# A change to a kernel

A Trainium2 kernel in raw Bass. Each change is traced through the code before it is run; then its result is given, and at the end why.

## The inputs

From the reference program:

~~~python
D_MODEL = 1024
BATCH = 1
SEQ = 512
DEPTH = 2
GRID_W = 64
CTX_LEN = 256
FOUR_GROUPS = 4
FOUR_GC = D_MODEL // 8
FOUR_WIDTH = FOUR_GROUPS * FOUR_GC
NA_HEADS = 8
NA_HEAD_DIM = D_MODEL // 16
NA_WIDTH = NA_HEADS * NA_HEAD_DIM
NA_WIN_ROWS = 8
NA_WIN_COLS = 16
POOL_SIZES = (2, 4, 8, 16)
POOL_GC = D_MODEL // len(POOL_SIZES)
MLP_HIDDEN = 4 * D_MODEL
N_MOD = 6
RMS_EPS = 1e-6
N_EVEN = (DEPTH + 1) // 2
N_ODD = DEPTH // 2
DEPTH_2 = 1
ATTN_HEAD_DIM = 64
ATTN_Q_HEADS = 16
ATTN_KV_HEADS = 2
ATTN_GROUP = ATTN_Q_HEADS // ATTN_KV_HEADS
ATTN_WIDTH = ATTN_Q_HEADS * ATTN_HEAD_DIM
ATTN_KV_WIDTH = ATTN_KV_HEADS * ATTN_HEAD_DIM
WINDOW = 128
ATTN_BLOCK = 128
HGRN_EXPAND = 128
HGRN_HEADS = D_MODEL // HGRN_EXPAND
HGRN_K = HGRN_EXPAND
HGRN_V = D_MODEL // HGRN_HEADS
HGRN_KEY_WIDTH = HGRN_HEADS * HGRN_K
HGRN_WIDTH = HGRN_HEADS * HGRN_V
CHUNK = 64
FFN_HIDDEN = -(-(8 * D_MODEL) // (3 * 256)) * 256
EPS = 1e-6
NEG_INF = -1e30
IN_WIDTH = sum(IN_SPLITS)
def setup_inputs(seed=0):
    out = dict(first_inputs(seed))
    for name, value in second_inputs(seed + 1).items():
        if name != "x":
            out[name + "_2"] = value
    return out
def setup_inputs(seed=0):
    import zlib
    import numpy as np
    out = dict(_drawn_inputs(seed))
    spreads = {}
    factors = {'norm1_g': 5.946,
     'q_norm_g': 8.0,
     'k_norm_g': 8.0,
     'rpb': 8.0,
     'norm_mix_g_2': 4.952,
     'b_in_2': 8.0,
     'attn_sinks_2': 58.927,
     'hgrn_lb_logits_2': 8.0,
     'hgrn_norm_g_2': 8.0,
     'norm_ffn_g_2': 3.247}
    for name, (base, spread) in spreads.items():
        noise = np.random.default_rng([zlib.crc32(name.encode()), seed]).standard_normal(out[name].shape)
        drawn = base * np.exp(spread * noise) if base else spread * noise
        out[name] = __import__('jax').numpy.asarray(drawn.astype(out[name].dtype))
    for name, factor in factors.items():
        out[name] = (out[name] * factor).astype(out[name].dtype)
    return out
~~~

## The kernel

This version passes the check below. Parts that the changes do not touch are left out, as marked.

~~~python
from contextlib import ExitStack
import numpy as np
import concourse.bass as bass
from concourse import mybir
F32 = mybir.dt.float32
F32R = mybir.dt.float32r
ALU = mybir.AluOpType
ACT = mybir.ActivationFunctionType
AX_X = mybir.AxisListType.X
P = 128
D = 1024
KC = D // P
S = 512
# ... lines 14 to 18 left out
KB = 1024
# ... lines 20 to 25 left out
FG = 4
RAW = 4
PLAN = [("v", 2), ("k", 2), ("q", 2), ("f", 2), ("wout", 4), ("mlp0", 32), ("pool", 4), ("mlp1", 32),
# ... lines 29 to 32 left out
    _at += _n
BLOCKS = _at
NORM = {"x": 0, "ctx": 1, "mlp0": 2, "pool": 3, "mlp1": 4, "mix2": 5, "ffn": 6, "final": 7}
H_FROM = {"mlp0": FIRST["wout"], "pool": FIRST["mlp0"] + 28, "mix2": FIRST["mlp1"] + 28,
          "ffn": FIRST["wout2"], "final": FIRST["ffn"] + 30}
# ... lines 38 to 44 stand in the diff
HG_HEADS = 8
def build_program(nc, t):
    es = ExitStack()
    with es:
        def sem(name):
            return es.enter_context(nc.semaphore(name))
        base = 16512
        def at(name, shape, dt, offset):
            return nc.alloc_sbuf_tensor_at(name, shape, dt, offset=base + offset)
        o = 0
        h = at("h", [P, KC, S], F32, o); o += 16 * KB
        uh = at("uh", [P, KC, S], F32R, o); o += 16 * KB
        ul = at("ul", [P, KC, S], F32R, o); o += 16 * KB
# ... lines 58 to 63 left out
        A = o
        o += 92 * KB
        con = at("con", [P, C_END + 3], F32, o); o += 1568
        vec = at("vec", [P, V_END + 5], F32, o); o += 640
        bmod = at("bmod", [P, 96], F32, o); o += 384
        modc = at("modc", [P, 96], F32, o); o += 384
# ... lines 70 to 75 left out
        rc = at("rc", [P, 2, 4], F32, o); o += 32
# ... lines 77 to 92 left out
        w4 = at("w4", [P, FG, P], F32, A + 61 * KB)
# ... lines 94 to 97 left out
        ff = at("ff", [P, FG, 2, S // 2], F32, A + 72 * KB)
        sc = at("sc", [P, 3, 2, S], F32, A + 68 * KB)
        pT = at("pT", [P, 2, 2, S], F32, A + 80 * KB)
        sq = at("sq", [P, 2, S], F32, A + 80 * KB)
        tt = at("tt", [P, 2, S], F32, A + 84 * KB)
        ysb = at("ysb", [P, 2, 4, P], F32, A + 80 * KB)
        cw = at("cw", [P, FG, 2 * P], F32, A + 84 * KB)
        sqs0 = at("sqs0", [P, S], F32, A + 88 * KB)
# ... lines 106 to 111 stand in the diff
        ml = at("ml", [P, KC, S], F32R, A + 48 * KB)
        rsb = at("rsb", [P, S], F32, A + 78 * KB)
        ccol = at("ccol", [P, 2], F32, A + 77 * KB)
        r1 = at("r1", [P, 2, S], F32, A + 64 * KB)
        v1 = at("v1", [P, 2, S], F32, A + 68 * KB)
        band = at("band", [P, 3, FG, 144], F32, A)
        zt = at("zt", [P, FG, 4, BC], F32, A + 16 * KB)
# ... lines 119 to 162 left out
        macc, mcol_full, mcol_used = sem("macc"), sem("mcol_full"), sem("mcol_used")
# ... lines 164 to 166 left out
        sq_summed, sq_ready, sq_added, sum_full, root_ready, rstd_ready, rms_full = (
            sem("sq_summed"), sem("sq_ready"), sem("sq_added"), sem("sum_full"), sem("root_ready"), sem("rstd_ready"), sem("rms_full"))
        t_ready, uhi_ready, ulo_ready = sem("t_ready"), sem("uhi_ready"), sem("ulo_ready")
        gain_ready = sem("gain_ready")
# ... lines 171 to 183 left out
        pt_full, pt_copied, o_full, o_hi, o_lo = sem("pt_full"), sem("pt_copied"), sem("o_full"), sem("o_hi"), sem("o_lo")
# ... lines 185 to 209 left out
        ident = con[:, C_ID:C_ID + P]
        ones_h = con[:, C_ONH:C_ONH + P]
        ones_v = con[:, C_ONV:C_ONV + P]
        sel = con[:, C_SEL:C_SEL + 2]
        one_col = con[:, C_ONE:C_ONE + 1]
        eps_col = con[:, C_EPS:C_EPS + 1]
# ... lines 216 to 218 left out
        def mod(layer, j, k):
            return modc[:, 48 * layer + 8 * j + k:48 * layer + 8 * j + k + 1]
# ... lines 221 to 252 left out
        def added(name):
            return 6 * (NORM[name] - 2 - (NORM[name] > NORM["mlp1"]))
        def norm_sqs(name):
            return sqs0 if name == "ctx" else sqs1
        def norm_banks(name):
            return bank[6], bank[7]
# ... lines 259 to 262 left out
        def mod_bank(p):
            return bank[0] if MOD_EARLY <= 2 * p < MOD_MID else bank[7]
        def mod_part(m):
            if MOD_EARLY <= m < MOD_MID:
# ... lines 267 to 270 left out
        def plain_gain(name, k):
# ... lines 272 to 274 left out
            return vec[:, c:c + 1]
        def h_wait(eng, name, k):
# ... lines 277 to 282 left out
            if name == "mlp1":
# ... lines 284 to 302 left out
        def _(sp):
# ... lines 304 to 308 left out
            def load_mod(m, q=0, per=0):
                if m < 2 and not per:
                    sp.wait_ge(mod0_full, 8)
                else:
                    mod_summed(sp, m - 2, q, per)
                if m == MOD_EARLY:
                    wait_block(sp, 7)
                sp.dma_start(mod_part(m), t["w_modr"][count(m, q, per)]).then_inc(mraw_full[m % 2], 16)
            sp.dma_start(craw[:], t["c_cols"]).then_inc(c_in, 16)
            sp.dma_start(con[:, 0:C_END], t["consts"]).then_inc(const_in, 16)
            sp.dma_start(vec[:, 0:V_END], t["vecs"]).then_inc(const_in, 16)
# ... lines 320 to 331 left out
            for b in range(8):
                if 4 <= b + 2 <= 8:
                    load(b + 2, t["w_in"][b + 2] if b < 6 else t["w_out"][0])
                if 2 * b < MOD_EARLY:
                    load_mod(2 * b)
                    load_mod(2 * b + 1)
# ... lines 338 to 345 left out
                if b == 5:
# ... lines 347 to 349 left out
                    mod_summed(sp, MOD_EARLY - 1)
# ... lines 351 to 355 left out
            for m in range(MOD_EARLY, MOD_MID):
                load_mod(m)
            sp.wait_ge(y_full, FG)
# ... lines 359 to 362 left out
            for m in range(MOD_MID, MOD0):
                load_mod(m)
            m0 = FIRST["mlp0"]
            with sp.Fori(0, 4) as q:
                for j in range(8):
# ... lines 368 to 375 stand in the diff
                if g == 0:
                    wait_block(sp, FIRST["pool"] - 1)
                    sp.dma_start(band[:], t["band"]).then_inc(band_in, 16)
            b0 = FIRST["mlp1"]
# ... lines 380 to 414 left out
        def _(act):
# ... lines 416 to 431 left out
            def squares(name, src, ks, n=S):
                i = NORM[name]
                for k in ks:
# ... lines 435 to 437 left out
                    elif i:
                        act.wait_ge(sum_full, i)
                    act.activation(sq[:, k % 2, 0:n], src[:, k, :], ACT.Square).then_inc(sq_ready, 1)
            def plain_highs(name, ks):
                for k in ks:
# ... lines 443 to 445 left out
                    act.activation(plain(name)[0][:, k, :], h[:, k, :], ACT.Identity, scale=plain_gain(name, k)).then_inc(xhi_ready, 1)
            def statistics(name, ks):
                for k in ks:
                    squares(name, h, (k,))
                    if name in EARLY:
                        plain_highs(name, (k,))
# ... lines 452 to 458 stand in the diff
                    if beside is not None and k in (2, 3):
                        split(beside, part=k - 2)
                    if between is not None and k == 6:
                        between()
# ... lines 463 to 467 left out
                    else:
                        ins = act.activation(hi[:, k, :], tt[:, k % 2, 0:n], ACT.Identity, bias=shift(k))
# ... lines 470 to 473 left out
            for k in range(KC):
                h_wait(act, "x", k)
                act.activation(sqx[:, k, :], h[:, k, :], ACT.Square).then_inc(sq_ready, 1)
# ... lines 477 to 481 left out
            def squares_ctx(ks):
                for k in ks:
                    h_wait(act, "ctx", k)
                    act.activation(sqc[:, k, :], ctxT[:, k, :], ACT.Square).then_inc(sq_ready, 1)
            rows_out(0)
            for k in range(KC):
                act.wait_ge(t_ready, k + 1)
                act.activation(uh[:, k, :], tt[:, k % 2, :], ACT.Identity, bias=mx[:, k, 0, 0:1]).then_inc(uhi_ready, 1)
# ... lines 490 to 499 left out
            def hn_square(i):
# ... lines 501 to 503 left out
                act.activation(sq[:, i % 2], hn_place(i)[0], ACT.Square).then_inc(hsq_ready, 1)
            def hn_root(i):
# ... lines 506 to 508 left out
                if HN[i][0] == "q":
                    act.activation(tt[:, i % 2], bank[6][:], ACT.Sqrt, bias=epsq_col, scale=float(DH)).then_inc(hroot_ready, 1)
                else:
                    act.activation(tt[:, i % 2], bank[6][:], ACT.Sqrt, bias=eps_col).then_inc(hroot_ready, 1)
            for b in range(8):
# ... lines 514 to 521 left out
                for half in range(2):
# ... lines 523 to 530 left out
                        act.wait_ge(bank_full[bi], used(b) + 1)
                        act.activation(vnat[:, 2 * half:2 * half + 2, BC * b:BC * b + BC],
                                       bank[bi][:].rearrange("p (a n) -> p a n", a=2), ACT.Copy).then_inc(bank_free[bi], 1)
                    if b >= 6:
                        act.wait_ge(bank_full[bi], used(b) + 1)
# ... lines 536 to 546 stand in the diff
                for e in range(2):
                    x = sc[:, i % 3, e, :]
                    act.wait_ge(smax, 2 * i + e + 1)
                    act.activation(x, x, ACT.Exp, scale=-1.0, bias=stat[:, 3 + 10 * (i % 2), e:e + 1],
                                   accum_out=stat[:, 7 + 10 * (i % 2), e:e + 1]).then_inc(p_exp, 1)
# ... lines 552 to 557 left out
            def o_high(hp):
                act.wait_ge(o_full, 4 * hp + 4)
                if hp == 0:
                    mod_summed(act, MOD_MID - 1)
                act.activation(uh[:, 4 + hp, :].rearrange("p (r w c) -> p w r c", r=ROWS, c=QC),
# ... lines 563 to 579 left out
            def mlp(layer, after):
                b0 = FIRST[f"mlp{layer}"]
                def group(q, last=False, first=False):
                    for j in range(8):
                        for half in range(2 if j < 4 else 0):
                            bi, m = bank_of(b0 + j, half), 2 * j + half
                            if first and j == 0:
# ... lines 587 to 589 left out
                                act.activation(r1[:, m % 2], tt[:, half], ACT.Relu, bias=ccol[:, half:half + 1]).then_inc(first_done, 1)
# ... lines 591 to 596 left out
                        if last and j >= 4:
                            if j < 7 or after not in EARLY:
                                statistics(after, (2 * (j - 4), 2 * (j - 4) + 1))
                            else:
                                statistics(after, (6,))
                                split(b0 + 33)
                                statistics(after, (7,))
# ... lines 604 to 608 left out
                root(after)
                if layer == 0:
                    split(b0 + 33)
            highs("mlp0", lambda k: mod(0, 3, k), uh)
# ... lines 613 to 620 left out
            highs("pool", lambda k: mod(1, 0, k), uh, between=lambda: pool_out(0))
            for g in range(1, FG):
                pool_out(g)
            for k in range(KC):
                h_wait(act, "mlp1", k)
                act.wait_ge(sum_full, NORM["mlp1"]) if k < 2 else act.wait_ge(sq_summed, k - 1)
                act.activation(sq[:, k % 2], h[:, k, :], ACT.Square).then_inc(sq_ready, 1)
            root("mlp1")
            highs("mlp1", lambda k: mod(1, 3, k), uh)
            mlp(1, "mix2")
            highs("mix2", None, uh)
# ... lines 632 to 634 left out
            for j in range(5):
                for half in range(2 if j < 4 else 1):
                    bi = bank_of(b0 + j, half)
                    out, col = (aqT[:, 2 * j + half, :], V_BQ + 2 * j + half) if j < 4 else (akT[:], V_BK)
                    if j == 0:
                        act.wait_ge(bank_free[bi], used(b0) + 1)
                        act.activation(out, tt[:, half], ACT.Identity, bias=vec[:, col:col + 1]).then_inc(first_done, 1)
                        continue
                    act.wait_ge(bank_full[bi], used(b0 + j) + 1)
                    act.activation(out, bank[bi][:], ACT.Identity, bias=vec[:, col:col + 1]).then_inc(bank_free[bi], 1)
                if j:
                    split(b0 + j + 2)
            def exp2(i):
# ... lines 648 to 651 left out
                for e in range(2):
                    act.wait_ge(smax2, 2 * i + e + 1)
                    act.activation(pn2[:, i % 2, e, 0:w + 1], sc2[:, i % 2, e, 0:w + 1], ACT.Exp, scale=-1.0, bias=stat[:, 3 + 10 * (i % 2), e:e + 1],
# ... lines 655 to 682 left out
            def gate_b(g):
                b = FIRST["gb"] + g
                for half in range(2):
                    bi, m = bank_of(b, half), 2 * g + half
                    act.wait_ge(bank_full[bi], used(b) + 1)
                    act.activation(GB_GATE[g][:, half], bank[bi][:], ACT.Sigmoid, bias=vec[:, V_BGB + m:V_BGB + m + 1]).then_inc(bank_free[bi], 1)
            def head_exps(n):
                act.wait_ge(diff_ready, 2 * n + 1)
                act.activation(ex[:, 1], ex[:, 0], ACT.Exp, scale=-1.0).then_inc(ex_done, 1)
# ... lines 692 to 698 left out
            def head_gate(n):
# ... lines 700 to 703 left out
                act.activation(hg[:, n % 2], bank[bank_of(b, half)][:], ACT.Sigmoid, bias=vec[:, V_BHG + n:V_BHG + n + 1]).then_inc(bank_free[bank_of(b, half)], 1)
            def head_q(n):
# ... lines 706 to 709 left out
                act.activation(sgm[:], bank[bank_of(b, 0)][:], ACT.Sigmoid, bias=vec[:, V_BHQ + n:V_BHQ + n + 1]).then_inc(q_sig, 1)
# ... lines 711 to 715 left out
            def head_f(n):
# ... lines 717 to 721 left out
                act.activation(lf[:], bank[bi][:], ACT.Sigmoid, bias=vec[:, V_BHF + n:V_BHF + n + 1]).then_inc(f_sig, 1)
                if n >= 2:
                    act.wait_ge(kr_done, n - 1)
                act.activation(hk[:, n % 2], bank[bi][:], ACT.Sigmoid, bias=lbs[:, 2, n:n + 1], scale=-1.0).then_inc(bank_free[bi], 1)
# ... lines 726 to 733 left out
            def head_root(n):
# ... lines 735 to 737 left out
                act.activation(ort[:], bank[4][:], ACT.Sqrt, bias=eps_col).then_inc(oroot_ready, 1)
# ... lines 739 to 774 left out
            for k in range(KC):
# ... lines 776 to 778 left out
                act.activation(uh[:, k, :], merged[:, k, :], ACT.Copy).then_inc(m_hi, 1)
# ... lines 780 to 787 left out
            highs("ffn", None, uh)
# ... lines 789 to 811 left out
        def _(pool):
# ... lines 813 to 818 left out
            def add_squares(name, ks, n=S):
                i, sqs = NORM[name], norm_sqs(name)
                for k in ks:
                    if k == 0:
                        continue
                    pool.wait_ge(sq_ready, 8 * i + k + 1)
                    if k == 1:
                        if i:
                            pool.wait_ge(sum_full, i)
                        pool.tensor_tensor(sqs[:, 0:n], sq[:, 0, 0:n], sq[:, 1, 0:n], ALU.add).then_inc(sq_added, 1)
                    else:
                        pool.wait_ge(sq_added, added(name) + k - 1)
                        pool.tensor_tensor(sqs[:, 0:n], sqs[:, 0:n], sq[:, k % 2, 0:n], ALU.add).then_inc(sq_added, 1)
            split(0)
            split(1)
            for k in range(1, KC):
                pool.wait_ge(sq_ready, KC + k + 1)
# ... lines 836 to 874 left out
            def mlp(layer, after):
                def group(q, last=False):
                    for j in range(8):
                        split(FIRST[f"mlp{layer}"] + j + 1, q, 8)
                        if last and j > 4:
                            add_squares(after, (2 * (j - 5), 2 * (j - 5) + 1))
# ... lines 881 to 883 left out
                add_squares(after, (6,))
# ... lines 885 to 909 left out
        def _(pe):
# ... lines 911 to 914 left out
            def product(b, xh, xl, q=0, per=0, nk=KC, ready=None, after=None):
                pe.wait_ge(split_lo, count(b, q, per) + 1)
                order = [(k, half) for k in range(nk) for half in range(2)] if ready else [(k, half) for half in range(2) for k in range(nk)]
                for k, half in order:
                    bi = bank_of(b, half)
                    if k == 0 and (per or b >= 2):
                        pe.wait_ge(bank_free[bi], used(b, q, per))
                    if ready and not half:
                        ready(k)
                    w = slice(P * half, P * half + P)
                    last = passes(bank[bi][:], wh[:, b % 2, k, w], wl[:, b % 2, k, w], xh[:, k, :], xl[:, k, :], k == 0, k == nk - 1)
                    if k == nk - 1:
                        last.then_inc(bank_full[bi], 1)
                        if after:
                            after(half)
            def normed(name):
                return lambda k: pe.wait_ge(ulo_ready, 8 * NORM[name] + k + 1)
            def product_by_token(b, first=0, nk=KC, ready=None):
                pe.wait_ge(split_lo, b + 1)
                for half in range(2):
# ... lines 935 to 937 left out
                    for a in range(2):
                        tok = slice(P * (2 * half + a), P * (2 * half + a) + P)
                        for k in range(nk):
                            if ready and half == 0 and a == 0:
                                ready(first + k)
                            last = passes(bank[bi][:, BC * a:BC * a + BC], uh[:, first + k, tok], ul[:, first + k, tok], wh[:, b % 2, k, :], wl[:, b % 2, k, :], k == 0, k == nk - 1)
                    last.then_inc(bank_full[bi], 1)
# ... lines 945 to 959 stand in the diff
                        pe.matmul(sums_[:, a:a + 1], norm_sqs(name)[:, P * a:P * a + P], ones_v[:, 0:1], start=(a == 0), stop=False, skip_group_check=True)
                    pe.wait_ge(sq_ready, 8 * i + 8)
                    for a in range(n // P):
                        last = pe.matmul(sums_[:, a:a + 1], sq[:, 1, P * a:P * a + P], ones_v[:, 0:1], start=False, stop=(a == n // P - 1), skip_group_check=True)
                last.then_inc(sum_full, 1)
            def norm_spread(name, n=S):
# ... lines 966 to 972 stand in the diff
                if name not in ("x", "ctx"):
                    keep_clock(2)
                norm_spread(name, n)
                if name not in ("x", "ctx"):
                    keep_clock(8)
            def first_product(name, b):
                def ready(k):
# ... lines 980 to 984 left out
                product(b, *plain(name), ready=ready)
            def mod_columns(p, q=0, per=0):
                if per or p:
                    pe.wait_ge(mcol_used, p + per // 2 * q if per else p)
                mod_summed(pe, 2 * p + 1, q, per)
                for a in range(4):
                    last = pe.matmul(mod_bank(p)[:, a:a + 1], acc[:, p % 2, P * a:P * a + P], one_col, start=True, stop=True)
                last.then_inc(mcol_full, 1)
            pe.wait_ge(const_in, 48)
            pe.wait_ge(csil_ready, 1)
            def sum_x():
                pe.wait_ge(x_added, KC - 1)
                for a in range(S // P):
                    last = pe.matmul(bank[6][:, a:a + 1], sqx[:, KC - 1, P * a:P * a + P], ones_v[:, 0:1], start=(a == 0), stop=(a == S // P - 1), skip_group_check=True)
                last.then_inc(sum_full, 1)
            def sum_ctx():
                pe.wait_ge(c_added, KC - 1)
                for a in range(L // P):
                    last = pe.matmul(bank[6][:, a:a + 1], sqc[:, KC - 1, P * a:P * a + P], ones_v[:, 0:1], start=(a == 0), stop=(a == L // P - 1), skip_group_check=True)
# ... lines 1004 to 1017 left out
            def chunk_products(b, k):
# ... lines 1019 to 1021 left out
                for half in range(2):
                    bi = bank_of(b, half)
                    for a in range(2):
                        tok = slice(P * (2 * half + a), P * (2 * half + a) + P)
                        out, wh_, wl_ = bank[bi][:, BC * a:BC * a + BC], wh[:, b, k, :], wl[:, b, k, :]
                        pe.matmul(out, uh[:, k, tok], wh_, start=(k == 0 and a == 0), stop=False, skip_group_check=True)
                        pe.matmul(out, uh[:, k, tok], wl_, start=False, stop=False, skip_group_check=True)
                        last = pe.matmul(out, ul[:, k, tok], wh_, start=False, stop=(k == KC - 1 and a == 1), skip_group_check=True)
                    if k == KC - 1:
                        last.then_inc(bank_full[bi], 1)
            def head_sum(i):
# ... lines 1033 to 1035 left out
                pe.matmul(bank[6][:], ones_h, sq[:, i % 2], start=True, stop=True).then_inc(hsum_full, 1)
# ... lines 1037 to 1067 left out
            def beside(b):
                def after(half):
                    if (b, half) in HN_AFTER:
                        head_sum(HN_AFTER[b, half])
                    if (b, half) in MOD_AT:
                        mod_columns(MOD_AT[b, half])
                return after
# ... lines 1075 to 1080 left out
            mod_columns(0)
            for b in range(2, 8):
# ... lines 1083 to 1091 left out
                product(b, uh, ul, after=beside(b))
            pe.wait_ge(w4_in, 32)
            pe.wait_ge(ctx_free, 4)
            for g in range(FG):
# ... lines 1096 to 1099 left out
            def fourier_y(g):
                if g == 0:
# ... lines 1102 to 1105 left out
                    pe.wait_ge(mcol_used, MOD_EARLY // 2)
# ... lines 1107 to 1126 left out
            fourier_y(0)
            for g in range(FG):
                if g < FG - 1:
                    fourier_y(g + 1)
# ... lines 1131 to 1137 stand in the diff
                if i == 0:
                    pe.wait_ge(four_lo, 4)
                    for n in range(len(HN)):
                        hn_wait_done(pe, n)
                elif i == 1:
                    pe.wait_ge(mcol_used, MOD_MID // 2)
# ... lines 1144 to 1154 left out
            def turn(i):
                if i == 0:
                    pe.wait_ge(y_ready, FG)
                for e in range(2):
# ... lines 1159 to 1161 left out
                    for c in range(4):
                        last = pe.transpose(bank[6 + e][:, P * c:P * c + P], sc[:, i % 3, e, P * c:P * c + P], ident)
                    last.then_inc(pt_full, 1)
            def values(i):
# ... lines 1166 to 1168 left out
                if w == 0 and hp >= 2:
                    pe.wait_ge(o_lo, hp - 1)
# ... lines 1171 to 1187 left out
                for half in range(2):
                    for k in range(KC):
                        last = pe.matmul(bank[4][:, half:half + 1], raw[:, b % RAW, k, P * half:P * half + P], mod(0, 3, k), start=(k == 0), stop=(k == KC - 1))
                last.then_inc(ccol_full, 1)
# ... lines 1192 to 1200 stand in the diff
                    for j in range(8):
                        if first and j == 0:
                            first_product("mlp0", b0)
                        elif j < 4:
                            product(b0 + j, uh, ul, q, 8, ready=normed(f"mlp{layer}") if j == (1 if first else 0) else None)
                        else:
                            product(b0 + j, ah, al, q, 8,
                                    ready=(lambda k: pe.wait_ge(a_lo, SQ0 + 32 * layer + k + 1 + 8 * q)) if j == 4 else None)
                        if layer == 0 and j in ((2, 4, 6) if first else (1, 3, 5)):
                            mod_columns(MOD0 // 2 + (j - 1) // 2, q, 6)
# ... lines 1211 to 1217 left out
            for g in range(FG):
                product_by_token(b0 + g, first=2 * g, nk=2, ready=normed("pool"))
            pe.wait_ge(band_in, 16)
            for m in range(KC):
# ... lines 1222 to 1229 left out
                for i in range(4):
                    lo, hi = max(0, P * i - 8), min(S, P * i + P + 8)
                    kind = 0 if i == 0 else 2 if i == 3 else 1
                    r = lo - (P * i - 8)
# ... lines 1234 to 1239 stand in the diff
            first_product("mix2", b0)
            for j in range(1, 4):
                product(b0 + j, uh, ul, ready=normed("mix2") if j == 1 else None)
            def half_and_half(b, first_by_token, q=0, per=0):
                pe.wait_ge(split_lo, count(b, q, per) + 1)
                for half in range(2):
# ... lines 1246 to 1248 left out
                    if half == (0 if first_by_token else 1):
                        for a in range(4):
                            tok = slice(P * a, P * a + P)
                            for k in range(KC):
                                last = passes(bank[bi][:, P * a:P * a + P], uh[:, k, tok], ul[:, k, tok], wh[:, b % 2, k, w], wl[:, b % 2, k, w], k == 0, k == KC - 1)
                    else:
                        for k in range(KC):
                            last = passes(bank[bi][:], wh[:, b % 2, k, w], wl[:, b % 2, k, w], uh[:, k, :], ul[:, k, :], k == 0, k == KC - 1)
# ... lines 1257 to 1272 left out
            def turn2(i):
# ... lines 1274 to 1276 left out
                for e in range(2):
                    for a in range(keys2(ITEMS2[i][1]) // P):
                        last = pe.transpose(bank[6][:, 2 * P * e + P * a:2 * P * e + P * a + P], pn2[:, i % 2, e, P * a:P * a + P], ident)
# ... lines 1280 to 1290 left out
            def gate_part(i):
# ... lines 1292 to 1299 left out
                for k in (2 * (i % 4), 2 * (i % 4) + 1):
                    last = passes(bank[7][:], wh[:, b % 2, k, w], wl[:, b % 2, k, w], uh[:, k, :], ul[:, k, :], k == 0, k == KC - 1)
# ... lines 1302 to 1313 left out
            for j in range(4, 8):
                product(FIRST["ga"] + j, ah, al, ready=(lambda k: pe.wait_ge(o2_lo, k + 1)) if j == 4 else None)
            def attend(n):
# ... lines 1317 to 1329 left out
                for a in range(4):
                    last = pe.transpose(bank[4][:, P * a:P * a + P], ex[:, 3, P * a:P * a + P], ident)
# ... lines 1332 to 1352 left out
            def out_sum(n):
                pe.wait_ge(osq_ready, n + 1)
                pe.matmul(bank[4][:], ones_v, osq[:], start=True, stop=True).then_inc(osum_full, 1)
            def unit(b, half):
# ... lines 1357 to 1359 left out
                if b < FIRST["gb"] and (b - FIRST["hgrn"]) % 4 == 1:
                    for a in range(2):
                        tok = slice(P * (2 * half + a), P * (2 * half + a) + P)
                        for k in range(KC):
                            last = passes(bank[bi][:, BC * a:BC * a + BC], uh[:, k, tok], ul[:, k, tok], wh[:, b % 2, k, :], wl[:, b % 2, k, :], k == 0, k == KC - 1)
                else:
                    w = slice(P * half, P * half + P)
                    for k in range(KC):
                        last = passes(bank[bi][:], wh[:, b % 2, k, w], wl[:, b % 2, k, w], uh[:, k, :], ul[:, k, :], k == 0, k == KC - 1)
# ... lines 1369 to 1383 left out
            for j in range(2, 8):
                if j < 4:
                    product(FIRST["gb"] + j, uh, ul)
                else:
                    product(FIRST["gb"] + j, ah, al, ready=(lambda k: pe.wait_ge(y_lo, k + 1)) if j == 4 else None)
            for j in range(4):
                product(FIRST["wout2"] + j, uh, ul, ready=(lambda k: pe.wait_ge(m_lo, k + 1)) if j == 0 else None)
            b0 = FIRST["ffn"]
            first_product("ffn", b0)
            for q in range(2):
                for j in range(1 - q, 12):
                    if j < 8:
                        product(b0 + 12 * q + j, uh, ul, ready=normed("ffn") if not q and j == 1 else None)
                    else:
                        product(b0 + 12 * q + j, ah, al, ready=(lambda k: pe.wait_ge(z_lo, k + 1 + 8 * q)) if j == 8 else None)
            for j in range(10):
                if j < 6:
                    product(b0 + 24 + j, uh, ul)
                else:
                    product(b0 + 24 + j, ah, al, nk=6, ready=(lambda k: pe.wait_ge(z_lo, 16 + k + 1)) if j == 6 else None)
            normalise("final")
        @block.vector
        def _(dve):
            def norm_factor(name, n=S):
                i, c = NORM[name], n // P
# ... lines 1409 to 1415 stand in the diff
                dve.tensor_tensor(mx[:, u], bank[4 + u % 2][:, 2 * P:2 * P + 4].rearrange("p (e a) -> p e a", a=2), b.to_broadcast([P, 2, 2]), ALU.add).then_inc(mod0_ready, 1)
                dve.wait_ge(mod0_ready, u + 1)
                out = gm[:, 0:2, :].rearrange("p a k -> p (a k)")[:, 2 * u:2 * u + 2]
                dve.scalar_tensor_tensor(out, mx[:, u, 1], 1.0, vec[:, V_G1 + u:V_G1 + u + 1].to_broadcast([P, 2]), ALU.add, ALU.mult).then_inc(gx_ready, 1)
                dve.wait_ge(gx_ready, u + 1)
            def norm(name, src, gain, shift, hi, lo, n=S):
                i, rms = NORM[name], norm_banks(name)[1]
                dve.wait_ge(rms_full, i + 1)
                def scaled(k):
                    if k >= 2:
                        dve.wait_ge(ulo_ready, 8 * i + k - 1)
                    dve.scalar_tensor_tensor(tt[:, k % 2, 0:n], src[:, k, :], gain(k), rms[:, 0:n], ALU.mult, ALU.mult).then_inc(t_ready, 1)
# ... lines 1428 to 1441 left out
                for k in range(KC + 1):
                    if k < KC:
                        scaled(k)
                    if k == 0 and name in EARLY:
                        dve.tensor_copy(rsb[:], rms[:]).then_inc(rsb_ready, 1)
# ... lines 1447 to 1453 left out
            def first_scale(name, b):
                for half in range(2):
                    bi = bank_of(b, half)
                    dve.wait_ge(bank_full[bi], used(b) + 1)
                    if half == 0:
                        dve.wait_ge(rsb_ready, EARLY[name] + 1)
                        dve.wait_ge(ulo_ready, 8 * NORM[name] + 8)
                    dve.tensor_tensor(tt[:, half], bank[bi][:], rsb[:], ALU.mult).then_inc(bank_free[bi], 1)
            def gain_of(n, scale, g):
                dve.scalar_tensor_tensor(gm[:, n, :], scale, 1.0, g, ALU.add, ALU.mult).then_inc(gain_ready, 1)
                dve.wait_ge(gain_ready, n - 1)
            def mod_sum(m, q=0, per=0):
                n, p = (4 * m + 4 * per * q, m // 2 + per // 2 * q) if per else (4 * m, m // 2)
                a, part, k0 = acc[:, m // 2 % 2], mod_part(m), 4 * (m % 2)
                dve.wait_ge(mraw_full[m % 2], 16 * (m // 2 + 1) + 8 * per * q if per else 16 * (m // 2 + 1))
                if m % 2 == 0:
                    if per and m == MOD0:
                        dve.wait_ge(mcol_full, p)
                    elif m >= 4:
                        dve.wait_ge(mcol_full, p - 1)
                    dve.tensor_scalar(a, part[:, 0], csil[:, 0, 0:1], None, ALU.mult).then_inc(macc, 1)
                for k in range(1 - m % 2, 4):
                    dve.wait_ge(macc, n + k)
                    dve.scalar_tensor_tensor(a, part[:, k], csil[:, k0 + k, 0:1], a, ALU.mult, ALU.add).then_inc(macc, 1)
            def mod_store(p, q=0, per=0):
                dve.wait_ge(mcol_full, p + 1 + per // 2 * q if per else p + 1)
                c = 16 + 4 * p
                if per:
                    c = c + 2 * per * q
                    out, b = modc[:, bass.ds(c, 4)], bmod[:, bass.ds(c, 4)]
                else:
                    out, b = modc[:, c:c + 4], bmod[:, c:c + 4]
                dve.tensor_tensor(out, mod_bank(p)[:, 0:4], b, ALU.add).then_inc(mcol_used, 1)
# ... lines 1487 to 1491 left out
            for k in range(1, KC):
                dve.wait_ge(sq_ready, k + 1)
# ... lines 1494 to 1498 left out
            norm("x", h, lambda k: gain_x(k, 0), lambda k: mx[:, k, 0, 0:1], uh, ul)
            norm_factor("ctx", L)
            norm("ctx", ctxT, lambda k: gain_x(k, 1), lambda k: mx[:, k, 0, 1:2], uch, ucl, L)
            def hn_scale(i):
                src, free, out = hn_place(i)
                dve.wait_ge(hroot_ready, i + 1)
                dve.reciprocal(tt[:, i % 2], tt[:, i % 2]).then_inc(hrstd_ready, 1)
                dve.wait_ge(hrstd_ready, i + 1)
                if HN[i][0] != "q":
                    dve.scalar_tensor_tensor(out, src, vec[:, V_KG:V_KG + 1], tt[:, i % 2], ALU.mult, ALU.mult).then_inc(free, 1)
                    return
                for w in range(QT):
                    last = dve.scalar_tensor_tensor(out[:, P * w:P * w + P].rearrange("p (r c) -> p r c", c=QC), by_column(src, QC * w, QC),
                                                    vec[:, V_QG:V_QG + 1], by_column(tt[:, i % 2], QC * w, QC), ALU.mult, ALU.mult)
                last.then_inc(free, 1)
            for p in range(3):
                mod_sum(2 * p)
                mod_sum(2 * p + 1)
                if p:
                    mod_store(p - 1)
            for b in range(3, 8):
                for half in (-1, 0, 1):
                    if (b, half) in HN_AFTER:
                        hn_scale(HN_AFTER[b, half])
                    if (b, half) == (3, 0):
                        mod_store(2)
            for a in range(2):
                dve.wait_ge(cw_full, a + 1)
                dve.tensor_copy(cw[:, 2 * a:2 * a + 2, :].rearrange("p a n -> p (a n)"), bank[4 + a][:]).then_inc(cw_ready, 1)
            mod_sum(MOD_EARLY)
            mod_sum(MOD_EARLY + 1)
# ... lines 1530 to 1539 stand in the diff
                if i >= 3:
                    dve.wait_ge(pt_full, 2 * (i - 2))
                else:
                    dve.wait_ge(four_full, 4)
                for e in range(2):
# ... lines 1545 to 1547 left out
            def normalise(i):
                dve.wait_ge(p_exp, 2 * i + 2)
                dve.reciprocal(stat[:, 9 + 10 * (i % 2), :], stat[:, 7 + 10 * (i % 2), :]).then_inc(p_recip, 1)
# ... lines 1551 to 1554 left out
            def o_low(hp):
                dve.wait_ge(o_hi, hp + 1)
                for w in range(QT):
                    out = by_column(ul[:, 4 + hp, :], QC * w, QC)
                    src = bank[2 + hp % 2][:, P * w:P * w + P].rearrange("p (r c) -> p r c", c=QC)
                    last = dve.tensor_tensor(out, src, by_column(f32(uh[:, 4 + hp, :]), QC * w, QC), ALU.subtract)
                last.then_inc(o_lo, 1)
# ... lines 1562 to 1569 left out
            def add_to_h(b, m, gate, q=0, per=0):
                bi = bank_of(b, m % 2)
                dve.wait_ge(bank_full[bi], used(b, q, per) + 1)
                if gate is None:
                    ins = dve.tensor_tensor(h[:, m, :], bank[bi][:], h[:, m, :], ALU.add)
                else:
                    ins = dve.scalar_tensor_tensor(h[:, m, :], bank[bi][:], gate, h[:, m, :], ALU.mult, ALU.add)
# ... lines 1577 to 1583 stand in the diff
                    dve.tensor_copy(ccol[:], bank[4][:, 0:2]).then_inc(ccol_ready, 1)
                for half in range(2):
                    add_to_h(b, 2 * (b - 8) + half, mod(0, 2, 2 * (b - 8) + half), 0)
# ... lines 1587 to 1596 stand in the diff
                b0, n0 = FIRST[f"mlp{layer}"], 32 * layer
                def group(q, last=False, first=False):
                    for j in range(8):
                        if first and j == 0:
                            first_scale("mlp0", b0)
                        if layer == 0 and j < 6:
                            mod_sum(MOD0 + j, q, 6)
# ... lines 1604 to 1620 left out
                        if layer == 0 and j in ((2, 4, 6) if first else (1, 3, 5)):
                            mod_store(MOD0 // 2 + (j - 1) // 2, q, 6)
# ... lines 1623 to 1632 left out
            norm("mlp0", h, lambda k: gm[:, 2, k:k + 1], lambda k: mod(0, 3, k), uh, ul)
# ... lines 1634 to 1636 left out
            gain_of(3, modc[:, 56:64], vec[:, V_G1 + 8:V_G1 + 16])
            gain_of(4, modc[:, 80:88], vec[:, V_G2 + 8:V_G2 + 16])
            dve.tensor_tensor(gm[:, 5, :], modc[:, 64:72], vec[:, V_PS:V_PS + 8], ALU.mult).then_inc(gain_ready, 1)
            norm_factor("pool")
            norm("pool", h, lambda k: gm[:, 3, k:k + 1], lambda k: mod(1, 0, k), uh, ul)
# ... lines 1642 to 1645 left out
            norm_factor("mlp1")
            norm("mlp1", h, lambda k: gm[:, 4, k:k + 1], lambda k: mod(1, 3, k), uh, ul)
            mlp(1)
            dve.tensor_tensor(lbs[:, 0, :], vec[:, V_LB:V_LB + 8], vec[:, V_LB + 8:V_LB + 16], ALU.subtract).then_inc(lb_ready, 1)
            dve.tensor_scalar(lbs[:, 2, :], vec[:, V_BHF:V_BHF + 8], -1.0, None, ALU.mult).then_inc(lb_ready, 0 + 1)
            norm_factor("mix2")
            norm("mix2", h, lambda k: vec[:, V_MIX + k:V_MIX + k + 1], None, uh, ul)
# ... lines 1653 to 1658 left out
            dve.tensor_tensor(av[:], bank[bank_of(b, 1)][:].rearrange("p (a n) -> p a n", a=4),
                              bvrow[:].rearrange("p (a n) -> p a n", a=1).to_broadcast([P, 4, P]), ALU.add).then_inc(bank_free[bank_of(b, 1)], 1)
            sinks = vec[:, V_SINK:V_SINK + 16].rearrange("p (e c) -> p c e", e=2)
# ... lines 1662 to 1673 left out
            def total2(i):
                dve.wait_ge(p2_exp, 2 * i + 2)
                dve.reciprocal(stat[:, 9 + 10 * (i % 2), :], stat[:, 7 + 10 * (i % 2), :]).then_inc(p2_recip, 1)
# ... lines 1677 to 1683 left out
            def gate_out(g):
                b, half = FIRST["ga"] + g // 2, g % 2
                dve.wait_ge(bank_full[bank_of(b, half)], used(b) + 1)
                dve.tensor_scalar(merged[:, g, :], bank[7][:], vec[:, V_BGA + g:V_BGA + g + 1], None, ALU.add).then_inc(bank_free[bank_of(b, half)], 1)
# ... lines 1688 to 1705 left out
            def merged_low(k):
                dve.wait_ge(m_hi, k + 1)
                dve.tensor_tensor(ul[:, k, :], merged[:, k, :], f32(uh[:, k, :]), ALU.subtract).then_inc(m_lo, 1)
# ... lines 1709 to 1724 left out
            def head_out(n):
# ... lines 1726 to 1730 left out
                dve.reciprocal(ort[:], ort[:]).then_inc(orstd_ready, 1)
# ... lines 1732 to 1745 left out
            def head_q(n):
# ... lines 1747 to 1750 left out
                dve.scalar_tensor_tensor(hq[:, n % 2], bank[bank_of(b, 0)][:], vec[:, V_BHQ + n:V_BHQ + n + 1], sgm[:], ALU.add, ALU.mult).then_inc(bank_free[bank_of(b, 0)], 1)
# ... lines 1752 to 1761 left out
            def head_scan(n):
# ... lines 1763 to 1771 left out
                dve.tensor_tensor(ex[:, 0].rearrange("p (j t) -> p j t", t=64), c, c[:, :, 31:32].to_broadcast([P, 8, 64]), ALU.subtract).then_inc(diff_ready, 1)
                dve.tensor_tensor(ex[:, 3].rearrange("p (j t) -> p j t", t=64), c[:, :, 63:64].to_broadcast([P, 8, 64]), c, ALU.subtract).then_inc(diff_ready, 1)
# ... lines 1774 to 1780 left out
            def pair_values(n, half):
# ... lines 1782 to 1787 left out
                dve.tensor_tensor(hv[:, i % 2, 2 * half:2 * half + 2, :], bank[bi][:].rearrange("p (a n) -> p a n", a=2), row.to_broadcast([P, 2, BC]), ALU.add)\
                   .then_inc(bank_free[bi], 1)
            def head_copy(n):
                dve.wait_ge(osq_ready, n + 1)
                dve.tensor_scalar(onum[:], bank[5][:], vec[:, V_HG + n:V_HG + n + 1], None, ALU.mult).then_inc(on_ready, 1)
# ... lines 1793 to 1834 left out
            norm("ffn", h, lambda k: vec[:, V_FFN + k:V_FFN + k + 1], None, uh, ul)
# ... lines 1836 to 1870 left out
            dve.wait_ge(rms_full, NORM["final"] + 1)
            for k in range(KC):
                dve.scalar_tensor_tensor(fin[:, k, :], h[:, k, :], vec[:, V_FIN + k:V_FIN + k + 1], norm_banks("final")[1][:], ALU.mult, ALU.mult).then_inc(out_ready, 1)
# ... lines 1874 to 1879 left out
def layout(i):
# ... lines 1881 to 1885 left out
    t["w_modf"] = blocks(i["w_mod"][0][:, :2048].reshape(D, 2, KC, P).transpose(0, 2, 1, 3).reshape(D, 2048))
# ... lines 1887 to 1892 left out
    for l in range(2):
        t[f"w1_{l}"] = blocks(i["w_mlp1"][l])
        t[f"w2_{l}"] = np.concatenate([blocks(i["w_mlp2"][l][D * q:D * q + D]) for q in range(4)])
# ... lines 1896 to 1908 left out
    q_, f_, v_, g_ = (w[:, x].reshape(D, 4, 2, P) for x in (hq, hf, hi, hg))
    t["w_hg"] = blocks(np.stack([q_[:, :, 0], f_[:, :, 0], v_[:, :, 0], v_[:, :, 1], q_[:, :, 1], f_[:, :, 1], g_[:, :, 0], g_[:, :, 1]], axis=2).reshape(D, 4 * D))
    t["w_out2"] = blocks(i["w_out_2"][0])
    gate, up = (i[n][0].reshape(D, 11, 1, BC) for n in ("w_ffn_gate_2", "w_ffn_up_2"))
    t["w_gu"] = blocks(np.concatenate([gate, up], axis=2).reshape(D, 22 * BC))
    down = np.zeros((3 * D, D), f)
    down[:2816] = i["w_ffn_down_2"][0]
    t["w_dn"] = np.concatenate([blocks(down[D * g:D * g + D]) for g in range(3)])
# ... lines 1917 to 1953 left out
    band = np.zeros((P, 3, FG, 144), f)
# ... lines 1955 to 1965 left out
def kernel(**inputs):
# ... lines 1967 to 1975 left out
    return got.transpose(1, 0, 2).reshape(D, S).T.reshape(1, S, D)
~~~

## The check

Each version is built for the chip and then run in the instruction-level simulator with its race detector on. The run must end, and the outputs must be finite and agree with the reference within bounds. A version can fail by a data race, a semaphore race, a deadlock, NaN or inf, wrong values, a read of memory that it has not written, or a refusal by the build. The simulator fills memory that was never written with NaN and refuses most reads of bytes that still belong to an earlier tile.

## Change 1, to the kernel above

~~~diff
--- before.py
+++ after.py
@@ -38,7 +38,7 @@
 EARLY = {"mlp0": 0, "mix2": 1, "ffn": 2}
 THIRD = {"mlp0": FIRST["mlp0"] + 2, "mix2": FIRST["aq"] + 2, "ffn": FIRST["ffn"] + 2}
 MOD0 = 16
-MOD_EARLY, MOD_MID = 6, 12
+MOD_EARLY, MOD_MID = 6, 10
 C_ID, C_ONH, C_ONE, C_EPS, C_EPSQ, C_ONV, C_SEL, C_END = 0, 128, 256, 257, 258, 259, 387, 389
 V_G1, V_G2, V_QG, V_KG, V_MIX, V_FFN, V_FIN, V_PS, V_HG, V_BQ, V_BK, V_BGA, V_BGB, V_BHQ, V_BHF, V_BHG, V_LB, V_SINK, V_END = (
     0, 16, 32, 33, 34, 42, 50, 58, 66, 74, 82, 83, 91, 99, 107, 115, 123, 139, 155)
@@ -106,6 +106,7 @@
         sqs1 = at("sqs1", [P, S], F32, A + 72 * KB)
         mask = at("mask", [P, 3, 256], F32, A + 24 * KB)
         acc = at("acc", [P, 2, 2 * BC], F32, A + 88 * KB)
+        rrow = at("rrow", [P, 2, P], F32, A + 88 * KB)
         ah = at("ah", [P, KC, S], F32R, A)
         al = at("al", [P, KC, S], F32R, A + 16 * KB)
         mh = at("mh", [P, KC, S], F32R, A + 32 * KB)
@@ -368,8 +369,8 @@
                     if j == 4:
                         sp.wait_ge(ccol_full, 1)
                     load(m0 + j, (t["w1_0"] if j < 4 else t["w2_0"])[4 * q + j % 4], q, 8)
-                    if j < 6:
-                        load_mod(MOD0 + j, q, 6)
+                    if j >= 2:
+                        load_mod(MOD0 + j - 2, q, 6)
             b0 = FIRST["pool"]
             for g in range(FG):
                 load(b0 + g, t["w_pool"][g], nk=2)
@@ -452,7 +453,8 @@
             def root(name, n=S):
                 i = NORM[name]
                 act.wait_ge(sum_full, i + 1)
-                act.activation(rc[:, 0, 0:n // P], norm_banks(name)[0][:, 0:n // P], ACT.Sqrt, bias=eps_col, scale=P / D).then_inc(root_ready, 1)
+                out, c = (rrow[:, 0, :], P) if name == "mlp1" else (rc[:, 0, 0:n // P], n // P)
+                act.activation(out, norm_banks(name)[0][:, 0:c], ACT.Sqrt, bias=eps_col, scale=P / D).then_inc(root_ready, 1)
             def highs(name, shift, hi, n=S, beside=None, between=None):
                 i = NORM[name]
                 for k in range(KC):
@@ -536,11 +538,15 @@
                         if b == 6 and half == 0:
                             act.wait_ge(vwin_in, 16 * 32)
                         act.activation(fT[:, 2 * (b - 6) + half, :], bank[bi][:], ACT.Copy).then_inc(bank_free[bi], 1)
-            for g in range(FG):
+            def y_copy(g):
                 act.wait_ge(y_full, g + 1)
                 if g >= 2:
                     act.wait_ge(four_full, g - 1)
                 act.activation(ysb[:, g % 2], bank[6 + g % 2][:].rearrange("p (a n) -> p a n", a=4), ACT.Copy).then_inc(y_ready, 1)
+            y_copy(0)
+            for g in range(FG):
+                if g < FG - 1:
+                    y_copy(g + 1)
                 act.wait_ge(four_full, g + 1)
                 act.activation(uh[:, g, :], bank[4 + g % 2][:], ACT.Copy).then_inc(four_hi, 1)
             def exp(i):
@@ -945,15 +951,18 @@
             def keep_clock(n):
                 for _ in range(n):
                     pe.matmul(bank[5][:, 0:P], ident, ident, start=True, stop=True)
+            def row_sum(k):
+                pe.wait_ge(sq_ready, 8 * NORM["mlp1"] + k + 1)
+                for a in range(S // P):
+                    last = pe.matmul(norm_banks("mlp1")[0][32 * a:32 * a + 32, 0:P], ones_v[:, 0:32], sq[:, k % 2, P * a:P * a + P], start=(k == 0), stop=(k == KC - 1), skip_group_check=True)
+                if k < KC - 1:
+                    last.then_inc(sq_summed, 1)
+                return last
             def norm_sum(name, n=S):
                 i, sums_ = NORM[name], norm_banks(name)[0]
                 if name == "mlp1":
-                    for k in range(KC):
-                        pe.wait_ge(sq_ready, 8 * i + k + 1)
-                        for a in range(n // P):
-                            last = pe.matmul(sums_[:, a:a + 1], sq[:, k % 2, P * a:P * a + P], ones_v[:, 0:1], start=(k == 0 and a == 0), stop=(k == KC - 1 and a == n // P - 1), skip_group_check=True)
-                        if k < KC - 1:
-                            last.then_inc(sq_summed, 1)
+                    row_sum(KC - 2)
+                    last = row_sum(KC - 1)
                 else:
                     pe.wait_ge(sq_added, added(name) + 6)
                     for a in range(n // P):
@@ -966,7 +975,10 @@
                 i, rms = NORM[name], norm_banks(name)[1]
                 pe.wait_ge(rstd_ready, i + 1)
                 for a in range(n // P):
-                    last = pe.matmul(rms[:, P * a:P * a + P], rc[:, 1, a:a + 1].to_broadcast([P, P]), ident, start=True, stop=True)
+                    if name == "mlp1":
+                        last = pe.matmul(rms[:, P * a:P * a + P], one_col[32 * a:32 * a + 1].to_broadcast([1, P]), rrow[32 * a:32 * a + 1, 1, :], start=True, stop=True)
+                    else:
+                        last = pe.matmul(rms[:, P * a:P * a + P], rc[:, 1, a:a + 1].to_broadcast([P, P]), ident, start=True, stop=True)
                 last.then_inc(rms_full, 1)
             def normalise(name, n=S):
                 norm_sum(name, n)
@@ -1131,7 +1143,7 @@
                 fourier_out(g)
                 if g == 0:
                     pe.wait_ge(bank_free[bank_of(6, 0)], used(6) + 1)
-                else:
+                elif g < 3:
                     mod_columns(MOD_EARLY // 2 + g - 1)
             def scores(i):
                 hp, w = PAIRS[i]
@@ -1192,9 +1204,10 @@
             for b in range(8, 12):
                 if b == 11:
                     shift_columns(FIRST["mlp0"])
-                product(b, uh, ul, ready=(lambda k: pe.wait_ge(o_lo, max(k - 3, 1))) if b == 8 else None)
+                product(b, uh, ul, ready=(lambda k: pe.wait_ge(o_lo, max(k - 3, 1))) if b == 8 else None,
+                        after=(lambda half: mod_columns(5) if half == 0 else None) if b == 9 else None)
                 if b % 2:
-                    mod_columns(MOD_MID // 2 + (b - 8) // 2)
+                    mod_columns(6 + (b - 8) // 2)
             def mlp(layer):
                 b0, i = FIRST[f"mlp{layer}"], NORM[f"mlp{layer}"]
                 def group(q, first=False):
@@ -1234,6 +1247,8 @@
                     last = pe.matmul(bank[4 + m % 2][:, lo:hi], zt[:, g, i, w], band[:, kind, g, r:r + hi - lo],
                                      start=(i == 0), stop=(i == 3), skip_group_check=True)
                 last.then_inc(yp_full, 1)
+                if m >= 2:
+                    row_sum(m - 2)
             normalise("mlp1")
             mlp(1)
             b0 = FIRST["aq"]
@@ -1409,7 +1424,10 @@
                 dve.wait_ge(root_ready, i + 1)
                 if i:
                     dve.wait_ge(rms_full, i)
-                dve.reciprocal(rc[:, 1, 0:c], rc[:, 0, 0:c]).then_inc(rstd_ready, 1)
+                if name == "mlp1":
+                    dve.reciprocal(rrow[:, 1, :], rrow[:, 0, :]).then_inc(rstd_ready, 1)
+                else:
+                    dve.reciprocal(rc[:, 1, 0:c], rc[:, 0, 0:c]).then_inc(rstd_ready, 1)
             def columns_ready(u):
                 dve.wait_ge(mod0_full, u + 1)
                 b = bmod[:, u:u + 9:8].rearrange("p (e a) -> p e a", a=1)
@@ -1530,10 +1548,10 @@
             for g in range(FG):
                 dve.wait_ge(four_hi, g + 1)
                 dve.tensor_tensor(ul[:, g, :], bank[4 + g % 2][:], f32(uh[:, g, :]), ALU.subtract).then_inc(four_lo, 1)
+                if g == 0:
+                    mod_sum(MOD_EARLY + 2)
+                    mod_sum(MOD_EARLY + 3)
                 if g < 2:
-                    mod_sum(MOD_EARLY + 2 * g + 2)
-                    mod_sum(MOD_EARLY + 2 * g + 3)
-                if g < 3:
                     mod_store(MOD_EARLY // 2 + g)
             def row_max(i):
                 dve.wait_ge(s_full, i + 1)
@@ -1577,7 +1595,6 @@
                 ins.then_inc(bank_free[bi], 1)
             mod_sum(MOD_MID)
             mod_sum(MOD_MID + 1)
-            gain_of(2, modc[:, 32:40], vec[:, V_G2:V_G2 + 8])
             for b in range(8, 12):
                 if b == 11:
                     dve.wait_ge(ccol_full, 1)
@@ -1587,10 +1604,14 @@
                     if b > 8:
                         plain_lows("mlp0", (2 * (b - 9) + half,))
                 if b == 8:
-                    mod_sum(MOD_MID + 2)
-                    mod_sum(MOD_MID + 3)
+                    mod_sum(12)
+                    mod_store(5)
+                    gain_of(2, modc[:, 32:40], vec[:, V_G2:V_G2 + 8])
+                    mod_sum(13)
                 if b % 2:
-                    mod_store(MOD_MID // 2 + (b - 8) // 2)
+                    mod_store(6 + (b - 8) // 2)
+                if b in (9, 10):
+                    mod_sum(b + 5)
             plain_lows("mlp0", (6, 7))
             dve.wait_ge(mcol_used, MOD0 // 2)
             def mlp(layer):
~~~

### Trace

1. The diff, in order.
- `MOD_MID` goes from 12 to 10. It feeds `mod_bank`, `mod_part`, the sp loads, `o_high`, `scores` and the DVE sums `mod_sum(MOD_MID)` and `mod_sum(MOD_MID + 1)`.
- New `rrow` [P,2,P], 1 KiB at A+88 KB, over `acc` and `sqs0`.
- sp: loads of modulation parts 16..21 move from j=0..5 to j=2..7.
- `root` and `norm_factor` use `rrow` for mlp1 instead of `rc`.
- ACT: `y_copy(g+1)` is issued ahead of the `four_hi` copy of g.
- PE: `row_sum(k)` writes bank[6] in quadrants 32a. `norm_spread` for mlp1 uses one-row operands.
- PE: Fourier loop calls `mod_columns` 3 and 4 only. Column set 5 moves into product 9 after half 0; sets 6 and 7 follow b=9 and b=11.
- PE: the pool loop calls `row_sum(m-2)`.
- DVE: Fourier loop sums 8 and 9 at g=0 and stores 3 and 4. The gain for n=2 moves into b=8 behind `mod_store(5)`. Parts 12..15 are summed at b=8, 8, 9, 10.

2. Does the Fourier section still progress? PE: `fourier_y(0)`; g=0: y(1), out(0); g=1: y(2), out(1), `mod_columns(3)`; g=2: y(3), out(2), `mod_columns(4)`; g=3: out(3). ACT: y_copy 0 and 1, then `four_hi` 1; y_copy(2) needs y_full 3 and four_full 1, then `four_hi` 2; y_copy(3) needs y_full 4 and four_full 2. DVE at g=0: four_lo 1, sums 8 and 9 (`mcol_full` ≥ 3), then `mod_store(3)` waiting for `mcol_full` 4. PE reaches set 3 with `mcol_used` 3, needing of ACT at most the copies that precede it. At g=1 DVE needs four_hi 2, then `mcol_full` 5, which PE gives after out(2), fed by y_copy(2). No cycle appears in the printed waits.

3. Is bank 0 released in time for scores? The i==1 wait is `mcol_used, MOD_MID // 2` = 5. Stores 0..4 give exactly 5, and `mod_bank` sends only p=3 and 4 to bank[0] (6 ≤ 2p < 10). The count agrees.

4. sp loads from 10. `load_mod(10)` waits for the sum of 8, behind `sp.wait_ge(y_full, FG)`. The exact place from `mod_part` is left out, so the overlap cannot be checked further. The ACT wait for sum `MOD_MID - 1` = 9 covers the early place, which now holds only parts 6..9.

5. Output-projection order. DVE sums 10 and 11 before the loop: `mcol_full` ≥ 4 holds. At b=8 it adds to h twice, sums 12 (`mcol_full` ≥ 5, macc from 48), then `mod_store(5)` waits for `mcol_full` 6. PE gives that after half 0 of product 9. Block 9 has no `ready`, so the order is half-major and `after(0)` runs before half 1. Set 5 needs `mcol_used` 5 and sum 11, both met. Half 0 of block 9 does not need DVE's work on block 9. Set 6 then needs `mcol_used` 6 and sum 13, and DVE does both before block 9's additions. No deadlock. At b=9, store 6 then sum 14; at b=10, sum 15; at b=11, store 7 waits for `mcol_full` 8, met after product 11. Total 8 stores, as `MOD0 // 2` asks.

6. Which bytes does the moved gain read? `mod_store(5)` has c = 16 + 20 = 36 and writes `modc[:, 36:40]`:
`dve.tensor_tensor(out, mod_bank(p)[:, 0:4], b, ALU.add).then_inc(mcol_used, 1)`.
The next DVE instruction is from
`gain_of(2, modc[:, 32:40], vec[:, V_G2:V_G2 + 8])`,
whose body starts with `dve.scalar_tensor_tensor(gm[:, n, :], scale, 1.0, g, ALU.add, ALU.mult)`. It reads `modc[:, 32:40]`, so half of its input was written by the instruction just ahead of it. Is there a wait between? The only wait in `gain_of`, on `gain_ready`, comes after the read. `mod_store` waits on `mcol_full` before the write and on nothing after it. A wait for `mcol_used` 6 would order the two; on DVE the first printed one after is `dve.wait_ge(mcol_used, MOD0 // 2)`, after the loop.

7. Could program order on one engine be enough? The Trainium skill's VectorE page says that the DRAIN does not make a same-engine read-after-write safe, and that AWS's compiler treats one as needing a semaphore. The kernel itself places such waits: `dve.wait_ge(macc, n + k)` between sum steps, `dve.wait_ge(mod0_ready, u + 1)` between the store to `mx` and its read, and `dve.wait_ge(hrstd_ready, i + 1)` after the reciprocal. In the old code `mod_store(5)` stood in the Fourier loop at g=2, far ahead of the gain, with all of attention's cross-engine waits between, such as PE's `mcol_used` 6 before scores i=1, whose results DVE waited for. That chain now covers only stores 0..4 (columns up to 35). Columns 36..39 have no ordering wait. This is an unordered write and read on every schedule.

8. `row_sum` in the pool loop. m=2 calls k=0, which needs sq_ready for h chunk 0; of PE's counts in this loop, that needs yp_full 1 only. ACT's k=2 waits for `sq_summed` 1, from row_sum(0). m=7 calls k=5; `norm_sum` adds 6 and 7. `sq_summed` ends at 7. Each of the four column tiles writes its own quadrant of bank[6], so the per-quadrant `start` at k=0 clears nothing of its neighbours. Every partition 0..127 is written, so `root` over [:, 0:128] reads written data.

9. mlp1 spread. The operands `one_col[32 * a:32 * a + 1]` and `rrow[32 * a:32 * a + 1, 1, :]` start in row groups 0, 32, 64, 96, at legal starts, and all four write bank[7] over 128 partitions with no wait between them. The skill's PSUM page warns that different row tiles may not write one bank at the same time. That is a second possible bank conflict, far later in the run. `rrow` row 1 is written by the reciprocal before `rstd_ready`; `rc` is not read for mlp1.

10. mlp0's delayed modulation loads: six loads per q remain, in order, and DVE's counts `16 * (m // 2 + 1) + 8 * per * q` are unchanged. Part 16 now follows the load of block m0+2. With RAW = 4 that slot's previous tenant is block m0-2, so it does not depend on the DVE work of j=0. No fault shows in the printed lines.

11. Weighing. The most certain fault is the gain read of `modc[:, 36:40]` directly behind its store on DVE without a wait, at b=8; it is met before the mlp1 row-tile conflict. The forecast is that the race detector reports a data race there.

Verdict before the run: it fails with a data race (chance of passing: 8 in 100).

### Result

The version failed with a data race.

~~~text
RaceCondition: Single-core race (core 0)
READ(modc_61) without proper synchronization with prior op WRITE(modc_61) which is DVE instruction #285, but this READ is only synchronized with DVE instructions through #283.
Prior Instruction I-12396 : DVE TensorTensor wait:S[mcol_full]>=6 out=[dt.float32@modc_61_set+36:[[96, 128], [1, 4]]] in=[dt.float32@bank7_set:[[512, 128], [1, 4]], dt.float32@bmod_60_set+36:[[96, 128], [1, 4]]] op=AluOpType.add  update:S[mcol_used]++1
Current Instruction I-12397 : DVE TensorScalarPtr out=[dt.float32@gm_63_set+16:[[48, 128], [1, 8]]] in=[dt.float32@modc_61_set+32:[[96, 128], [1, 8]], 1, dt.float32@vec_59_set+16:[[160, 128], [1, 8]]] op0=AluOpType.add reverse0=False op1=AluOpType.mult reverse1=False apply_transpose=False is_tensor_scalar_addr=False is_scalar_tensor_tensor=True is_tensor_tensor_scan=False negate_second_output=False  update:S[gain_ready]++1
~~~

## Trying a fix

Step 6 found this, and step 7 supplied its rule: I-12396 (DVE #285) stores `modc` 36..39; I-12397 reads 32..39, synchronized only through #283. The repair must wait for `mcol_used` 6 between `mod_store(5)` and `gain_of`. No other printed place repeats the slip.

~~~diff
--- before.py
+++ after.py
@@ -1607,4 +1607,5 @@
                     mod_sum(12)
                     mod_store(5)
+                    dve.wait_ge(mcol_used, 6)
                     gain_of(2, modc[:, 32:40], vec[:, V_G2:V_G2 + 8])
                     mod_sum(13)
~~~

Stores 0 to 5 raise `mcol_used` to exactly 6, and the next increment comes later on DVE, so the wait orders the read without a deadlock or a change of count. Two faults may have been hidden: the row tiles of step 9 writing bank[7], and readers of `gm` on ACT, whose waits stand in left-out lines and whose gain now follows block 8's additions. A pass is likelier than not. Chance of passing: 77 in 100.

The patched version failed with a data race.

~~~text
PsumBankConflict: PSUM bank conflict (core 0): PE WRITE(bank7) and the earlier PE WRITE(bank7) both use PSUM bank 7, partitions 0-31, and nothing orders them: the earlier instruction is PE instruction #3189 and engine PE is only synchronized with PE instructions through #3186. PSUM collision: two Tensor Engine matmuls from different row tiles (stationary operands at SBUF partitions 0 and 32, tiling mode 32x128) write the same PSUM bank quadrant (partitions 0-127 and 0-127) without ordering. The PE array runs different row tiles of one tiling mode concurrently; on trn2 this is NRT error 1004 (PSUM_COLLISION) at 4 or more fp32 columns per matmul and silently wrong sums at 1-2 columns. Order the two with a semaphore wait, or put them on different banks. (neuron-cc's scheduler fences such pairs, in a pass concourse does not run; Tile serializes the accesses to each PSUM bank.)
[cut]
~~~

### A second try, on top of the first

The first fault is gone: the run passes the gain and shows the conflict foreseen in step 9. In `norm_spread`, the change's mlp1 branch takes one-row operands from partition 32a, so each a uses its own row tile, while all four outputs lie in bank[7] over partitions 0 to 127. The message pairs partitions 0 and 32, a=0 and a=1; the earlier write is PE #3189 and PE is synchronized only through #3186. Its end is cut. No wait stands between the four matmuls. The repair must order them or use one row tile. `root` and the reciprocal fill all 128 rows of `rrow`, so column 32a of `ident`, broadcast as a full-height stationary operand, selects row 32a without any new semaphore. `row_sum` contracts over all 128 partitions and does not repeat the slip.

~~~diff
--- before.py
+++ after.py
@@ -977,5 +977,5 @@
                 for a in range(n // P):
                     if name == "mlp1":
-                        last = pe.matmul(rms[:, P * a:P * a + P], one_col[32 * a:32 * a + 1].to_broadcast([1, P]), rrow[32 * a:32 * a + 1, 1, :], start=True, stop=True)
+                        last = pe.matmul(rms[:, P * a:P * a + P], ident[:, 32 * a:32 * a + 1].to_broadcast([P, P]), rrow[:, 1, :], start=True, stop=True)
                     else:
                         last = pe.matmul(rms[:, P * a:P * a + P], rc[:, 1, a:a + 1].to_broadcast([P, P]), ident, start=True, stop=True)
~~~

Each stationary operand now spans 128 partitions, so no two row tiles meet in bank[7]. The product is row 32a times one plus finite rows times zero, which keeps the value; `rstd_ready` already covers the whole reciprocal, and no count or space changes. The remaining risk is a later fault that this one hid, or a non-finite row of `rrow`, which `row_sum` over all four quadrants makes unlikely. A pass is expected. Chance of passing: 87 in 100.

The patched version passed the check.

The run confirms both repairs: the wait had already cleared the `modc` race in the first try, and the full-height `ident` selector clears the row-tile conflict. Together they cure the faults and add no needless order. Only the one-row operands of mlp1's spread are given up; `rrow` and `row_sum` stay. The `ident` hunk was run only with the wait in place, and the patched version was not run on a chip. Neither try's "must" is the whole choice: any chain of waits that covers the store would order the gain, and the second message also offers different banks.

## Why change 1 failed

The rule for the gain is that a VectorE read of what the preceding instruction wrote needs a semaphore wait. It comes from the Trainium skill's VectorE page, which measured stale reads, so a chip is at risk too. Before the change, PE's wait for `mcol_used` 6 ahead of the `i == 1` scores, with DVE's wait for those scores, ordered the store before the gain.

For the spread, the second message gives the rule: matmuls from different row tiles of one tiling mode that write one bank quadrant need order or different banks. Full-height operands in `rc` protected it before.

The trace in hindsight. The forecast was right, and steps 6 and 7 decided it.

Steps 2, 4, 8 and 10 rest partly on left-out lines; the passing run of the patched version met no deadlock, race or wrong value there.

Step 9 called the mlp1 spread a second possible conflict, far later in the run. The first try's run confirmed it: once the wait was in place, the check stopped at exactly those matmuls.

To carry over. When a change moves a producer next to its reader on the VectorE queue, or lowers a constant that sets a wait's count, check that a wait before the read still covers the producer, on its own semaphore at its new count or through a chain of other waits. When it cuts matmul operands to a few rows, check that different row tiles do not write one PSUM bank quadrant without order.
